# A change to a kernel

A Trainium2 kernel in Tile. Each change is traced through the code before it is run; then its result is given, and at the end why.

## The inputs

From the reference program:

~~~python
D_MODEL = 1024
BATCH = 1
SEQ = 512
DEPTH = 1
CHUNK = 64
EPS = 1e-6
A_HEADS = 8
A_DK = 128
A_DV = 256
CONV_W = 4
B_HEADS = 4
B_DK = 256
B_DV = 512
ROPE_BASE = 10000.0
D_FF = 4 * D_MODEL
A_QK = A_HEADS * A_DK
A_V = A_HEADS * A_DV
B_QK = B_HEADS * B_DK
B_V = B_HEADS * B_DV
IN_SIZES = (A_QK, A_QK, A_V, A_V, A_HEADS, A_HEADS, B_QK, B_QK, B_V, B_V, D_MODEL, D_MODEL)
D_IN = sum(IN_SIZES)
kernel_name = "hybrid_gdn_retention_sandwich_block"
_drawn_inputs = setup_inputs
def setup_inputs(seed: int = 0) -> dict:
    key = jax.random.key(seed)
    ks = jax.random.split(key, 16)
    L = DEPTH
    def nrm(k, shape, fan_in):
        return jax.random.normal(k, shape, jnp.float32) * fan_in ** -0.5
    def gain(k, shape):
        return 1.0 + 0.05 * jax.random.normal(k, shape, jnp.float32)
    x = jax.random.normal(ks[0], (BATCH, SEQ, D_MODEL), jnp.float32)
    dt = jnp.exp(jax.random.uniform(ks[8], (L, A_HEADS), jnp.float32,
                                    minval=math.log(1e-3), maxval=math.log(1e-1)))
    dt_bias = dt + jnp.log(-jnp.expm1(-dt))
    a_log = jnp.log(jax.random.uniform(ks[9], (L, A_HEADS), jnp.float32, minval=1.0, maxval=16.0))
    return {
        "x": x,
        "norm_mix_pre": gain(ks[1], (L, D_MODEL)),
        "norm_mix_post": gain(ks[2], (L, D_MODEL)),
        "norm_mlp_pre": gain(ks[3], (L, D_MODEL)),
        "norm_mlp_post": gain(ks[4], (L, D_MODEL)),
        "w_in": nrm(ks[5], (L, D_MODEL, D_IN), D_MODEL),
        "conv_a": nrm(ks[6], (L, CONV_W, 2 * A_QK + A_V), CONV_W),
        "a_log": a_log,
        "dt_bias": dt_bias,
        "norm_a": gain(ks[7], (L, A_DV)),
        "norm_b": gain(ks[10], (L, B_V)),
        "w_br_a": nrm(ks[11], (L, A_V, D_MODEL), A_V),
        "w_br_b": nrm(ks[12], (L, B_V, D_MODEL), B_V),
        "w_out": nrm(ks[13], (L, D_MODEL, D_MODEL), D_MODEL),
        "w_up": nrm(ks[14], (L, D_MODEL, D_FF), D_MODEL),
        "w_down": nrm(ks[15], (L, D_FF, D_MODEL), D_FF),
    }
def setup_inputs(seed=0):
    import zlib
    import numpy as np
    out = dict(_drawn_inputs(seed))
    spreads = {}
    factors = {}
    for name, (base, spread) in spreads.items():
        noise = np.random.default_rng([zlib.crc32(name.encode()), seed]).standard_normal(out[name].shape)
        drawn = base * np.exp(spread * noise) if base else spread * noise
        out[name] = __import__('jax').numpy.asarray(drawn.astype(out[name].dtype))
    for name, factor in factors.items():
        out[name] = (out[name] * factor).astype(out[name].dtype)
    return out
~~~

## The kernel

This version passes the check below. Parts that the changes do not touch are left out, as marked.

~~~python
import itertools
from contextlib import ExitStack
import numpy as np
import concourse.bass as bass
import concourse.tile as tile
from concourse import mybir
from concourse._compat import with_exitstack
F32 = mybir.dt.float32
F32R = mybir.dt.float32r
I32 = mybir.dt.int32
BF16 = mybir.dt.bfloat16
AF = mybir.ActivationFunctionType
# ... lines 13 to 15 left out
P = 128
T = 512
D = 1024
# ... lines 19 to 38 left out
    same = (s // 64) == (t // 64)
# ... lines 40 to 52 left out
def hybrid_block_kernel(ctx: ExitStack, tc: tile.TileContext, a: dict, out: bass.AP):
# ... lines 54 to 67 left out
    sm = ctx.enter_context(tc.tile_pool(name="sm", bufs=2))
# ... lines 69 to 81 left out
    def weights(src, k0, nk, c0, ncols, keep=None, paced=True):
# ... lines 83 to 86 left out
        load = nc.sync.dma_start(
            raw[:, :n].rearrange("p (k c) -> p k c", k=nk),
            src[k0 * P : (k0 + nk) * P, c0 : c0 + ncols].rearrange("(k p) c -> p k c", p=P),
        )
        pace(load)
        with ExitStack() as behind:
            for mark in marks if i < 9 else ():
                behind.enter_context(tc.issue_after(mark.ins))
            return split_weights(raw, n, nk, keep, ahead[0] if i >= 6 else 0)
    latest = [None]
    def pace(load):
# ... lines 98 to 107 left out
        with tc.issue_after(load.ins):
# ... lines 109 to 115 left out
    def add_block():
        dst, src, _ = later_adds.pop(0)
        tc.keep_in_program_order(nc.gpsimd.dma_start(dst, src, accum_op=ALU.add))
# ... lines 119 to 253 left out
    def token_product(quarters, tokens=(0, 1)):
        pinned = []
        def product(pss, x, ks, wts, first):
            wh, wl = wts
            xh, xl = quarters[x]
            for t in tokens:
                tt = slice(t * P, (t + 1) * P)
                for kk in range(2):
                    k = 2 * ks + kk
                    lhs, rhs = (xh[:, k, tt], xl[:, k, tt]), (wh[:, kk, :], wl[:, kk, :])
                    tick(1536)
                    for i in range(3):
                        m = nc.tensor.matmul(
                            pss[t], lhs[i // 2], rhs[i % 2],
                            start=first and k + i == 0, stop=k + i == 5, skip_group_check=not first,
                        )
                        if pinned:
                            tc.keep_in_program_order(m)
                        pinned.append(m)
        return product
    def feature_major(src, xs, c0, ncols, kts, krow0=0, keeps=None, kept=None):
        nf = ncols // P
        pss = [psm.tile([P, xs[0].shape[2]], F32, tag="mm", name="mm") for _ in range(nf)]
        step = 1024 // ncols
        for k0 in range(0, kts, step):
            i = k0 // step
            if keeps is None or i not in kept:
                got = weights(src, krow0 + k0, step, c0, ncols, keeps and keeps[i])
                if keeps:
                    kept[i] = got
            wh, wl = kept[i] if keeps else got
            for f in range(nf):
                fs = slice(f * P, (f + 1) * P)
                for kk in range(step):
                    kt = k0 + kk
                    mm3(
                        pss[f],
                        (wh[:, kk, fs], wl[:, kk, fs]),
                        (xs[0][:, kt, :], xs[1][:, kt, :]),
                        kt == 0,
                        kt == kts - 1,
                    )
        return pss
    def token_major(src, lhs, c0, kts, krow0=0):
        pss = [psm.tile([P, T], F32, tag="mm", name="mm") for _ in range(4)]
        for k0 in range(0, kts, 2):
            wh, wl = weights(src, krow0 + k0, 2, c0, 512)
            for t in range(4):
                tt = slice(t * P, (t + 1) * P)
                for kk in range(2):
                    kt = k0 + kk
                    mm3(
                        pss[t],
                        [x[:, tt] for x in lhs(kt)],
                        (wh[:, kk, :], wl[:, kk, :]),
                        kt == 0,
                        kt == kts - 1,
                    )
        return pss
    def x_tile(kt):
        return [x[:, kt, :] for x in xs]
    def rsqrt(xv, n, name):
        yi = sm.tile([P, n], I32, tag=f"rs_i{n}", name="rs_i")
        y = sm.tile([P, n], F32, tag=f"rs_{name}", name="rs_y")
        t = sm.tile([P, n], F32, tag=f"rs_t{n}", name="rs_t")
        nc.vector.tensor_scalar(yi, xv.bitcast(I32), 1, None, ALU.logical_shift_right)
        nc.vector.tensor_scalar(y.bitcast(I32), yi, -1, 1597463007, ALU.mult, ALU.add)
        for _ in range(3):
            nc.vector.scalar_tensor_tensor(t, y, -0.5, y, ALU.mult, ALU.mult)
            nc.vector.tensor_tensor(t, t, xv, ALU.mult)
            nc.vector.scalar_tensor_tensor(y, t, 1.5, y, ALU.add, ALU.mult)
        return y
    def split_from(ps, hi, lo, scale):
        nc.scalar.activation(hi, ps, AF.Copy, scale=scale)
        nc.vector.scalar_tensor_tensor(lo, ps, scale, hi, ALU.mult, ALU.subtract)
    cmat = cp.tile([P, 2 * P], F32, name="cmat")
    ident, tri = cmat[:, 0:P], cmat[:, P : 2 * P]
    ab = cp.tile([P, 16], F32, name="ab")
    ones = cp.tile([P, P], F32, name="ones")
    vecs = cp.tile([P, 18], F32, name="vecs")
    convw = cp.tile([P, P], F32, name="convw")
    na, nb = vecs[:, 0:2], vecs[:, 2:18]
    def transpose(ps, src):
        nc.tensor.transpose(ps, src, ident)
    xs = [act.tile([P, 8, T], F32R, tag="actT", name="actT") for _ in range(2)]
    eg = cp.tile([P, 4, 8], F32, name="eg")
    neg_eg = cp.tile([P, 4, 8], F32, name="neg_eg")
# ... lines 341 to 356 stand in the diff
    def rows_to_features(xn, t, dst):
        tt = slice(t * P, (t + 1) * P)
        for half in range(2):
            ps = psx.tile([P, 4, P], F32, tag="dl", name="tr", bufs=3)
            for kk in range(4):
                k = half * 4 + kk
                transpose(ps[:, kk, :], xn[:, k * P : (k + 1) * P])
            ks = slice(half * 4, half * 4 + 4)
            nc.scalar.copy(dst[0][:, ks, tt], ps)
            nc.vector.tensor_tensor(dst[1][:, ks, tt], ps, dst[0][:, ks, tt], ALU.subtract)
    forms = ExitStack()
    pf = forms.enter_context(tc.tile_pool(name="pf", bufs=1))
    class Halves:
        def __init__(self, n, tiles):
            self.n, self.tiles = n, tiles
        def __getitem__(self, key):
            p, n, *rest = key
            i = (n.start if isinstance(n, slice) else n) // self.n
            o = i * self.n
            n = slice(n.start - o, n.stop - o) if isinstance(n, slice) else n - o
            return self.tiles[i][(p, n, *rest)]
    def two_halves(pool, name, tag, n, width):
        return Halves(n, [
            pf.tile([P, 2048], F32, tag=tag, name=name)[:, : n * width].rearrange("p (n w) -> p n w", n=n),
            pool.tile([P, n, width], F32, name=name),
        ])
    delta_rule = ExitStack()
    pa = delta_rule.enter_context(tc.tile_pool(name="pa", bufs=1))
    kf = two_halves(pa, "kf", "f0", 4, T)
    kd = two_halves(pa, "kd", "f1", 12, P)
    rt = two_halves(pa, "rt", "f2", 16, P)
    rinv = pa.tile([P, 32], F32, name="rinv")
    br = pa.tile([P, 32], F32, name="br")
    brd = pa.tile([P, 32], F32, name="brd")
    for i in range(2):
        nc.gpsimd.memset(rt.tiles[i], 0.0)
    with tc.tile_pool(name="xp", bufs=2) as xp:
        warm = xp.tile([P, T], BF16, name="warm", bufs=1)
        nc.vector.memset(warm, 0.0)
        nc.vector.memset(ones, 1.0)
        first = xp.tile([1, 1], F32, name="first", bufs=1)
        nc.scalar.activation(first, ones[0:1, 0:1], AF.Sqrt)
        nc.scalar.dma_start(cmat[:, 0:P], a["c_mat"][:, 0:P])
        nrow = xp.tile([8, P], F32, name="nrow", bufs=1)
        nc.scalar.dma_start(nrow, a["norm_mix_pre"][0].rearrange("(k c) -> k c", c=P))
        pw = psm.tile([P, T], F32, tag="mm", name="warm")
        def keep_warm(n):
            for _ in range(n):
                tc.keep_in_program_order(nc.tensor.matmul(pw, warm[:, 0:P], warm, start=True, stop=True))
        k_acc = cp.tile([P, 4, D], F32R, tag="acc", name="keep")
        kept = [(k_acc[:, 2 * i, :], k_acc[:, 2 * i + 1, :]) for i in range(2)]
        for _ in range(2):
            w = act.tile([P, 2, D], F32R, tag="og", name="keep")
            kept.append((w[:, 0, :], w[:, 1, :]))
        xts, raws = [], []
        for pair in range(2):
            for t in (2 * pair, 2 * pair + 1):
                xt = xp.tile([P, D], F32, tag="x", name="x", bufs=4)
                nc.sync.dma_start(xt, x_d[t * P : (t + 1) * P, :])
                xts.append(xt)
            for j in (2 * pair, 2 * pair + 1):
                raw = xp.tile([P, 1024], F32, tag="kraw", name="kraw", bufs=4)
                nc.sync.dma_start(
                    raw.rearrange("p (k c) -> p k c", k=2),
                    w_in[2 * j * P : (2 * j + 2) * P, OFF_KA : OFF_KA + 512].rearrange("(k p) c -> p k c", p=P),
                )
                raws.append(raw)
                next(loads)
        pin = tc.keep_in_program_order
        keep_warm(8)
        wf = xp.tile([P, 8], F32, name="wf", bufs=1)
        pv = psx.tile([P, 4, P], F32, tag="dl", name="tr", bufs=3)
        pin(nc.tensor.transpose(pv[:, 0, 0:8], nrow, ident[0:8, 0:8]))
        pin(nc.vector.tensor_copy(wf, pv[:, 0, 0:8]))
        keep_warm(10)
        def squares(t):
            v = xp.tile([P, 1], F32, tag="xv", name="xv")
            junk = xp.tile([P, D], BF16, tag="junk", name="junk")
            pin(nc.scalar.activation(junk, xts[t], AF.Square, accum_out=v))
            return v
        def rstd(v, into=None):
            pin(nc.vector.tensor_scalar(v, v, -0.5 / D, -0.5 * EPS, ALU.mult, ALU.add))
            return root_of_minus_half(v, (lambda ins: into.append(pin(ins))) if into is not None else pin)
# ... lines 440 to 505 left out
        with tc.issue_after(later_in.ins):
# ... lines 507 to 526 left out
        with ExitStack() as behind:
            for mark in marks:
                behind.enter_context(tc.issue_after(mark.ins))
# ... lines 530 to 568 left out
    class Clock:
# ... lines 570 to 573 left out
        def matmul(self, *args, **kwargs):
            m = tc.keep_in_program_order(nc.tensor.matmul(*args, **kwargs))
# ... lines 576 to 581 left out
        def transpose(self, ps, src, by=None):
            tc.keep_in_program_order(nc.tensor.transpose(ps, src, ident if by is None else by))
            self.now += 0.109
        def vector(self, us, after=0.0):
# ... lines 586 to 590 left out
        def done(self, name, after=0.0):
            self.events[name] = self.now + after
        def start(self, chain, after=0.0):
# ... lines 594 to 598 left out
        def step(self, item):
            try:
                w = next(item[1])
                item[0] = w if isinstance(w, str) else self.now + w
            except StopIteration:
                self.chains.remove(item)
        def run(self, fillers):
            fillers = list(fillers)
            current = None
            while True:
                due = [c for c in self.chains if self.ready(c[0]) <= self.now]
                if due:
                    self.step(min(due, key=lambda c: self.ready(c[0])))
# ... lines 612 to 634 left out
    def product_features(src, xs, c0, ncols, kts, krow0, finish):
        nf = ncols // P
        pss = [psm.tile([P, T], F32, tag="mm", name="mm") for _ in range(nf)]
        step = 1024 // ncols
        for k0 in range(0, kts, step):
            clock.vector(1.2)
            wh, wl = weights(src, krow0 + k0, step, c0, ncols)
            for f in range(nf):
                fs = slice(f * P, (f + 1) * P)
                for kk in range(step):
# ... lines 645 to 650 left out
                    if kk + 1 < step:
                        yield
                if k0 + step == kts:
                    finish(f, pss[f])
                yield
    def product_tokens(src, c0, kts, finish):
        pss = [psm.tile([P, T], F32, tag="mm", name="mm") for _ in range(4)]
        for k0 in range(0, kts, 2):
            clock.vector(1.2)
            wh, wl = weights(src, k0, 2, c0, 512)
# ... lines 661 to 681 left out
    def small_chain():
# ... lines 683 to 693 left out
        with tc.high_priority(SMALL_PRIO):
# ... lines 695 to 707 left out
            tc.keep_in_program_order(nc.scalar.activation(ea, ab[:, 0:8], AF.Exp))
# ... lines 709 to 733 left out
        for g4 in range(2):
            gb = pa2.tile([P, 16, P], F32, tag="vt", name="gb", bufs=2)
            rows = g_d[16 * g4 : 16 * g4 + 16].rearrange("n t -> (n t)")
            nc.gpsimd.dma_start(gb.rearrange("p n t -> p (n t)"), rows.partition_broadcast(P))
# ... lines 738 to 748 left out
            clock.done(f"decay{g4}", DECAY_US + 5 * g4)
# ... lines 750 to 760 left out
    class Rows2:
        def __init__(self, parts):
            self.parts = parts
        def __getitem__(self, key):
            p, t, cs = key
            return self.parts[t // 2][p, t % 2, cs]
    class Rows:
        def __init__(self, rows, feature):
            self.rows, self.feature = rows, feature
        def __call__(self, t):
            return self.rows(t)
    def conv_silu(ps, ch, y, th=None):
        def tap(j):
            return convw[:, j * 32 + ch : j * 32 + ch + 1]
        with tc.high_priority(CONV_PRIO):
# ... lines 776 to 779 left out
            if th is None:
                with tc.issue_after(exps[-1].ins):
# ... lines 782 to 790 left out
    def sum_squares(pt, dst):
        for c in range(4):
            junk = sm.tile([P, 480], BF16, tag="junk", name="junk", bufs=1)[:, :P]
# ... lines 794 to 819 left out
    def ya_filler(g2):
        def make():
# ... lines 822 to 847 left out
            clock.done(f"ya{g2}")
        return make
    with delta_rule:
        mt = acc_tile = None
        ssks = [pa2.tile([P, 16], F32, name=f"ssk{g4}") for g4 in range(2)]
        def key_tile(h, ps, th=None):
# ... lines 854 to 859 left out
            clock.done(f"key{h}", TOK_US)
        def keys_chain(g4):
# ... lines 862 to 891 left out
            clock.done(f"mt{g4}")
        rn_all = []
        def base_inverse():
# ... lines 895 to 939 left out
            clock.done("inverse", INV_US)
        def double_blocks():
# ... lines 942 to 987 left out
            clock.done("doubled")
        vts, qfs, rqs, rows_of, ogs, zzs = {}, {}, {}, {}, {}, {}
        def value_chain(g2, f, pss):
# ... lines 991 to 994 left out
            early = g2 < 2 and f % 2
            if not early:
                yield from clock.bank()
            pt = to_tokens(vt[:, f].rearrange("p c n -> p (c n)"), chain_bank if early else token_bank)
            if not early:
# ... lines 1000 to 1005 left out
            clock.done(f"v{g2}{f}", clock.vector(0.7, 0.2) + VT_US)
        def query_chain(g2, pss):
# ... lines 1008 to 1014 left out
            for hh in range(2):
# ... lines 1016 to 1020 left out
                for c in range(4):
                    cs = slice(c * P, (c + 1) * P)
                    clock.matmul(pk[:, c, :], kf[:, h, cs], qf[:, hh, cs], start=True, stop=True)
# ... lines 1024 to 1030 left out
            clock.done(f"q{g2}")
# ... lines 1032 to 1050 left out
        def gate_filler(g2):
            def make():
                zz = zzs[g2] = pa2.tile([P, 4, T], F32, tag="zz", name="zz")
                def finish(t, ps):
                    with tc.issue_after(exps[-1].ins):
                        nc.scalar.activation(zz[:, t, :], ps, AF.Silu)
                yield from product_tokens(w_in, OFF_ZA + g2 * 512, 8, finish)
                clock.done(f"z{g2}", 1.0)
            return make
        def late_gates_filler():
# ... lines 1061 to 1117 left out
            clock.done("z2", 2.0)
# ... lines 1119 to 1123 left out
            clock.done("z3", 2.0)
        def recurrence(g2):
# ... lines 1126 to 1129 left out
            for c in range(4):
                cs = slice(c * P, (c + 1) * P)
                nn = [4 * (h0 + hh) + c for hh in range(2)]
                vx = vt[:, :, c, :]
                hs = [slice(0, 2), slice(2, 4)]
                if c:
                    ks = chain_bank()
                    for hh in range(2):
                        clock.matmul(ks[:, hs[hh], :], kf[:, h0 + hh, cs], state[:, hs[hh], :], start=True, stop=True)
                    with tc.high_priority(REC_PRIO):
                        for hh in range(2):
                            nc.vector.scalar_tensor_tensor(
                                vx[:, hs[hh], :], ks[:, hs[hh], :], neg_eg[:, c, h0 + hh : h0 + hh + 1], vx[:, hs[hh], :],
# ... lines 1143 to 1146 left out
                    for hh in range(2):
                        clock.matmul(qs[:, hs[hh], :], qf[:, hh, cs], state[:, hs[hh], :], start=True, stop=True)
                    yield KS_US - (clock.now - t1)
                px = chain_bank()
                for hh in range(2):
                    clock.matmul(px[:, hs[hh], :], rt[:, nn[hh], :], vx[:, hs[hh], :], start=True, stop=True)
                vn = pa2.tile([P, 4, P], F32, tag="vn", name="vn")
                with tc.high_priority(REC_PRIO):
                    for w, scale in ((vx, brd), (vn, br))[c == 3 :]:
                        for hh in range(2):
                            nc.scalar.activation(w[:, hs[hh], :], px[:, hs[hh], :], AF.Copy, scale=scale[:, nn[hh] : nn[hh] + 1])
                yield PX_US
                if c < 3:
                    pc = chain_bank()
                    for hh in range(2):
                        clock.matmul(pc[:, hs[hh], :], kd[:, 3 * (h0 + hh) + c, :], vx[:, hs[hh], :], start=True, stop=True)
                    with tc.high_priority(REC_PRIO):
                        if c:
                            for hh in range(2):
                                nc.vector.scalar_tensor_tensor(
                                    state[:, hs[hh], :], state[:, hs[hh], :], egl[:, c, h0 + hh : h0 + hh + 1], pc[:, hs[hh], :],
# ... lines 1168 to 1172 left out
                if c:
                    with tc.high_priority(OUT_PRIO):
                        for hh in range(2):
                            nc.scalar.activation(
                                vx[:, hs[hh], :], qs[:, hs[hh], :], AF.Copy, scale=eg[:, c, h0 + hh : h0 + hh + 1]
                            )
                po = chain_bank()
                for hh in range(2):
                    clock.matmul(po[:, hs[hh], :], dall[:, nn[hh], :], vn[:, hs[hh], :], start=True, stop=True)
# ... lines 1182 to 1186 left out
                for hh in range(2):
                    junk = sm.tile([P, 480], BF16, tag="junk", name="junk", bufs=1)[:, :256].rearrange("p (a n) -> p a n", a=2)
                    nc.scalar.activation(
                        junk, vx[:, hs[hh], :], AF.Square, accum_out=sso[:, 4 * hh + c : 4 * hh + c + 1]
# ... lines 1191 to 1199 left out
        def gate_chain(g2):
# ... lines 1201 to 1211 left out
            clock.done(f"gate{g2}")
# ... lines 1213 to 1229 left out
            clock.done(f"og{g2}")
# ... lines 1231 to 1267 left out
        for step in first_keys_filler():
            while any(clock.ready(c[0]) <= clock.now for c in clock.chains):
                clock.step(next(c for c in clock.chains if clock.ready(c[0]) <= clock.now))
# ... lines 1271 to 1299 left out
    with tc.tile_pool(name="pb", bufs=1) as pb_:
# ... lines 1301 to 1333 left out
        def scores(h, rows):
# ... lines 1335 to 1337 left out
            og = features(h - 1, rows) if rows else None
# ... lines 1339 to 1346 left out
            done = 0
            for i in range(4):
# ... lines 1349 to 1363 left out
                sh, sl = sall[:, done : done + n2], sall[:, done + n2 : done + 2 * n2]
                done += 2 * n2
# ... lines 1366 to 1369 left out
        def features(h, rows):
            return gated_features(rows, lambda f: nb[:, 4 * h + f : 4 * h + f + 1])
        def outputs(h, scs):
# ... lines 1373 to 1381 left out
            ss = pb_.tile([P, 4], F32, tag="oss", name="oss")
            for j in range(4):
# ... lines 1384 to 1394 left out
                nc.scalar.activation(tmp("osq"), ps, AF.Square, accum_out=ss[:, j : j + 1])
            v = pb_.tile([P, 4], F32, tag="ov", name="ov")
            nc.vector.tensor_scalar(v, ss, 1.0 / 512, EPS, ALU.mult, ALU.add)
            rstd = rsqrt(v, 4, "b")
            for t in range(4):
                nc.scalar.mul(o[:, t, :], o[:, t, :], rstd[:, t : t + 1])
# ... lines 1401 to 1411 left out
        rows = None
        for h in range(4):
            scs, og = scores(h, rows)
# ... lines 1415 to 1432 left out
            rows = outputs(h, scs)
        og = features(3, rows)
# ... lines 1435 to 1439 left out
        def gate_b(t, half, src):
            hs = slice(half * 512, half * 512 + 512)
            tb = gates[t // 2][:, t % 2, hs]
# ... lines 1443 to 1447 left out
            nc.vector.tensor_tensor(m, m, ya[t // 2][:, t % 2, hs], ALU.add)
# ... lines 1449 to 1457 left out
        for pair in (1, 0):
            pss = [[psm.tile([P, T], F32, tag="mm", name="mm") for _ in range(2)] for _ in range(2)]
            for i in range(2):
                t = 2 * pair + i
                tt = slice(t * P, (t + 1) * P)
                for half in range(2):
                    hs = slice(half * 512, half * 512 + 512)
                    for kt in range(4):
                        mm3(
                            pss[i][half], [o[:, kt, tt] for o in og], [w[:, 0, hs] for w in kept[kt]], kt == 0, kt == 3
                        )
                    m = gates[pair][:, i, hs]
                    total = pss[i][half]
                    if t < 2:
                        rest, total = ya[t // 2][:, t % 2, hs], acc_rows(t, half)
# ... lines 1473 to 1485 left out
    with tc.tile_pool(name="pm", bufs=1) as pm:
        rows_in = []
        def broadcast_row(vec, tag):
            w = pm.tile([P, D], F32, tag=tag, name=tag)
# ... lines 1490 to 1494 left out
        hn = [pm.tile([P, 8, T], F32R, tag=f"hn{i}", name="hn") for i in range(2)]
        def row_tiles(src, lhs, krow0, keeps, done, order):
            kept = {}
            for tiles in order:
                pss = [[psm.tile([P, T], F32, tag="mm", name="mm") for _ in range(2)] for _ in tiles]
                def product(i, half, kt):
                    wh, wl = kept[kt]
                    hs = slice(half * 512, half * 512 + 512)
                    mm3(pss[i][half], lhs(kt, tiles[i]), (wh[:, 0, hs], wl[:, 0, hs]), kt == 0, kt == 7)
                if len(tiles) == 2:
                    for kt in range(8):
                        if kt == 6 and len(raw_pools) == 1:
                            raw_pools.append((pm, "raw"))
# ... lines 1508 to 1515 left out
                for i, t in enumerate(tiles):
                    done(t, pss[i])
        hss = [slice(half * 512, half * 512 + 512) for half in range(2)]
        def norm_halves(parts):
            ss = sm.tile([P, 2], F32, tag="nh_s", name="nh_s")
            v = sm.tile([P, 2], F32, tag="nh_v", name="nh_v")
            for half, (p, then) in enumerate(parts):
                junk = pm.tile([P, 512], BF16, tag="junk", name="junk")
                nc.scalar.activation(junk, p, AF.Square, accum_out=ss[:, half : half + 1])
                then(half)
            nc.vector.tensor_scalar(v[:, 0:1], ss[:, 0:1], -0.5 / D, -0.5 * EPS, ALU.mult, ALU.add)
            nc.vector.scalar_tensor_tensor(v[:, 1:2], ss[:, 1:2], -0.5 / D, v[:, 0:1], ALU.mult, ALU.add)
            return root_of_minus_half(v[:, 1:2])
        def add_normed(t, parts, w, order=(0, 1)):
            fw = pm.tile([P, D], F32, tag="ym", name="fw", bufs=4)
            def weigh(i):
                half = order[i]
                nc.vector.tensor_tensor(fw[:, hss[half]], parts[half], w[:, hss[half]], ALU.mult)
            y = norm_halves([(parts[half], weigh) for half in order])
            for half in range(2):
                x = x2[:, t, hss[half]]
                nc.vector.scalar_tensor_tensor(x, fw[:, hss[half]], y, x, ALU.mult, ALU.add)
            return fw
# ... lines 1539 to 1548 left out
        def s4_keep():
            return [halves(pm.tile([P, 4, T], F32R, tag="s4", name="keep"))]
        def mix_done(t, ps):
            xn = add_normed(t, ps, wpost)
            y = norm_halves([(x2[:, t, hs], lambda half: None) for hs in hss])
            for half in range(2):
                hs = hss[half]
                nc.vector.scalar_tensor_tensor(xn[:, hs], x2[:, t, hs], y, wmlp[:, hs], ALU.mult, ALU.mult)
            rows_to_features(xn, t, hn)
        keeps = [None] * 3 + og_keeps() + s4_keep() + four_keeps(pm, "r4")
# ... lines 1559 to 1576 left out
        class Squares:
            def __init__(self, grp):
                self.r = pm.tile([P, 2, 2, 4, 256], F32, tag="r4", name="r4")
                og = [act.tile([P, 2, 4, 256], F32R, tag="og", name="ffq") for _ in range(2)]
                a2 = act.tile([P, 2, 2, 4, 256], F32R, tag="actT", name="ffq")
                self.a2 = a2
                self.dst = {
                    "11": [og[0][:, 0], og[0][:, 1]],
                    "12": [a2[:, 0, 0], a2[:, 1, 0]],
                    "22": [a2[:, 0, 1], a2[:, 1, 1]],
                }
                s23 = act.tile([P, 2, 2, 4, 256], F32R, tag="actT", name="ffq")
                s4 = pm.tile([P, 2, 4, 256], F32R, tag="s4", name="ffq")
                for i, s in enumerate((og[1], s23[:, 0], s23[:, 1], s4)):
                    self.dst[f"s{i + 1}"] = [s[:, 0], s[:, 1]]
            def fs(self, name, f):
                return [w[:, f : f + 2, :] for w in self.dst[name]]
            def take(self, kh, f, ps, th=None):
                r = self.r[:, kh, :, f, :]
                if th is not None:
                    square_relu(ps, r[:, th], None if th else [w[:, f, :] for w in self.dst["11"]])
                elif kh:
                    square_relu(
                        ps.rearrange("p (h t) -> p h t", h=2), r, [self.a2[:, i, :, f, :] for i in range(2)]
                    )
                else:
                    square_relu(ps.rearrange("p (h t) -> p h t", h=2), r, None)
                    split(r[:, 0], [w[:, f, :] for w in self.dst["11"]])
            def first_sums(self, f):
                fs = slice(f, f + 2)
                r11, r21, r22 = self.r[:, 0, 0, fs, :], self.r[:, 0, 1, fs, :], self.r[:, 1, 1, fs, :]
                nc.vector.tensor_tensor(r22, r21, r22, ALU.subtract)
                nc.vector.tensor_tensor(r21, r11, r21, ALU.subtract)
                nc.vector.tensor_tensor(r11, r22, r11, ALU.subtract)
                self.sums_mark = split(r11, self.fs("s2", f))[0]
            def other_sums(self, f, last):
                r, fs = self.r[:, :, :, f : f + 2, :], lambda name: self.fs(name, f)
                for name in ("s1", "s4", "s3") if last else ("s1", "s3", "s4"):
                    if name == "s4":
                        nc.vector.tensor_tensor(r[:, 1, 0], r[:, 1, 0], r[:, 0, 0], ALU.add)
                    split(r[:, int(name != "s3"), int(name != "s4")], fs(name))
        def seven_down(grp, x):
            src = w_down[grp * D : (grp + 1) * D, :]
            plain, summed = block_products(src, down_sums[grp], token_product(x))
            def add(th, ch, parts, op=ALU.add, new=False, prio=400):
                with tc.high_priority(prio):
                    for t in range(2):
                        dst = facc[:, 2 * th + t, hss[ch]]
                        if not new or grp:
                            nc.vector.tensor_tensor(dst, dst, parts[t], op)
                        elif op is ALU.add:
                            nc.scalar.copy(dst, parts[t])
                        else:
                            nc.scalar.mul(dst, parts[t], -1.0)
            a = bank(psx)
            plain(a, "11", 0, 0, True)
            add(0, 0, a, new=True, prio=100)
            b = bank(psm)
            plain(b, "12", 1, 0, True)
            add(0, 0, b, prio=0)
            c = bank(psm)
            def s1():
                summed(c, "s1", 1, True)
                add(1, 1, c, new=True)
            def s2():
                summed(a, "s2", 2, False)
                add(0, 1, a, ALU.subtract, new=True)
            def s3():
                summed(a, "s3", 3, False)
                add(1, 1, a, ALU.subtract)
            for step in (s1, s2) if grp == 3 else (s2, s1, s3):
                step()
            plain(c, "s4", 1, 512, False)
            add(0, 1, c, prio=0)
            if grp < 3:
                summed(a, "22", 4, False)
                add(1, 0, a, new=True)
                return
            early = []
            for t in range(2):
# ... lines 1657 to 1663 stand in the diff
                kept = pm.tile([P, 8, T], F32R, tag=f"hn{i // 4}", name="keep").rearrange("p k t -> p (k t)")
                for ks in range(2):
                    hi, lo = (kept[:, 1024 * h : 1024 * h + 1024] for h in (2 * ks, 2 * ks + 1))
                    ws[name, ks] = split_weights(down_sums[3].raw(i, ks), 1024, 2, (hi, lo))
            r, q = [Finish(2 + t) for t in range(2)]
            full, cols = slice(0, 512), (slice(0, 256), slice(256, 512))
            def last(t, c, pss, name, first):
                for ks in range(2):
                    wts = [w[:, :, c] for w in ws[name, ks]]
                    token_product(x, (t,))(pss, name, ks, wts, first)
            def add(t, c, ps, half, op=ALU.add):
                dst = facc[:, 2 + t, hss[half]][:, c]
                return nc.vector.tensor_tensor(dst, dst, ps[:, c], op)
            pin = tc.keep_in_program_order
            last(0, full, a, "s3", False)
            with tc.high_priority(400):
                add(0, full, a[0], 1, ALU.subtract)
                add(0, full, a[0], 0)
            r.columns(512, 512)
# ... lines 1683 to 1699 stand in the diff
            last(1, cols[1], (None, e[:, cols[1]]), "22", True)
# ... lines 1701 to 1724 stand in the diff
                return nc.vector.tensor_tensor(self.fw[:, cs], facc[:, self.t, cs], wpost[:, cs], ALU.mult)
            def mean(self):
                i, v = self.done, self.v
                s, self.done = self.ss[:, i : i + 1], i + 1
                if i:
                    return nc.vector.scalar_tensor_tensor(
                        v[:, i : i + 1], s, -0.5 / D, v[:, i - 1 : i], ALU.mult, ALU.add
                    )
                return nc.vector.tensor_scalar(v[:, 0:1], s, -0.5 / D, -0.5 * EPS, ALU.mult, ALU.add)
            def columns(self, c0, n):
# ... lines 1735 to 1745 stand in the diff
                pin(nc.vector.scalar_tensor_tensor(x, self.fw[:, cs], self.y, x, ALU.mult, ALU.add))
                eng.dma_start(self.rows[:, cs], x)
        up_keeps, kept = four_keeps(pm, "facc") + four_keeps(act, "actT"), {}
        for grp in range(4):
            sq = Squares(grp)
            for th in (None,) if grp else (1, 0):
                tt = slice(0, T) if th is None else slice(256 * th, 256 * th + 256)
                pss = feature_major(
                    w_up, [h[:, :, tt] for h in hn], grp * 1024, 512, 8, 0, None if grp else up_keeps, kept
                )
                for f in range(4):
                    sq.take(0, f, pss[f], th)
            if not grp:
                facc = pm.tile([P, 4, D], F32, tag="facc", name="facc")
            for f in (0, 2):
                pss = feature_major(w_up, hn, grp * 1024 + 512 + f * P, 256, 8)
                with tc.high_priority(150):
                    for i in range(2):
                        sq.take(1, f + i, pss[i])
                    sq.first_sums(f)
                sq.other_sums(f, grp == 3)
            if grp == 2:
                for t in range(2):
                    with tc.issue_after(latest[0].ins):
                        nc.sync.dma_start(out[0, t * P : (t + 1) * P, :], x2[:, t, :])
            seven_down(grp, sq.dst)
_INS = [
    "x", "norm_mix_pre", "norm_mix_post", "norm_mlp_pre", "norm_mlp_post", "w_in", "conv_a", "a_log",
    "dt_bias", "norm_a", "norm_b", "w_br_a", "w_br_b", "w_out", "w_up", "w_down",
]
def kernel(**inputs):
    import concourse.bacc as _bacc
    from concourse.bass_utils import run_bass_kernel_spmd as _run
    nc = _bacc.Bacc("TRN2", target_bir_lowering=False, num_devices=1)
    given = {name: np.ascontiguousarray(inputs[name]) for name in _INS}
    given.update(shape_constants())
    arrays, aps = {}, {}
    for name, v in given.items():
        arrays[f"in_{name}_dram"] = v
        aps[name] = nc.dram_tensor(
            f"in_{name}_dram", v.shape, mybir.dt.from_np(v.dtype), kind="ExternalInput"
        ).ap()
    out = nc.dram_tensor("out_0_dram", (1, T, D), F32, kind="ExternalOutput").ap()
    with tile.TileContext(nc) as tc:
        hybrid_block_kernel(tc, aps, out)
    r = _run(nc, [arrays], core_ids=[0])
    return r.results[0]["out_0_dram"]
~~~

## The check

Each version is built for the chip and then run in the instruction-level simulator with its race detector on. The run must end, and the outputs must be finite and agree with the reference within bounds. A version can fail by a data race, a semaphore race, a deadlock, NaN or inf, wrong values, a read of memory that it has not written, or a refusal by the build. The simulator fills memory that was never written with NaN and refuses most reads of bytes that still belong to an earlier tile. Tile gives a tile its slot at its first write; tiles of one tag take their slots in the order in which the code first writes them, while other ready work may be reordered; a deadlock over slots is found when the kernel is built. The race detector takes semaphore waits and drains, with what follows from them, as order. Queue order serves between TensorE's matmuls and transposes, except in the row-tile case below; on another engine it does not order a compute instruction's write after an earlier compute instruction's read, whatever the distance. It also counts as data races, when nothing orders them, two engines on one PSUM bank and 32-partition quadrant, reads included; two matmuls from different row tiles of one tiling mode into one bank and quadrant; and two Pool instructions in which different Q7 cores both read or both write the same 16 partitions, the cores being counted from each operand's start partition. A wait on an engine's compute instruction covers its earlier compute instructions. Most reads of SBUF or PSUM bytes last written under another tensor's name are refused, padding included.

## Change 1, to the kernel above

~~~diff
--- before.py
+++ after.py
@@ -341,16 +341,16 @@
     egl = cp.tile([P, 4, 8], F32, name="egl")
     beta = cp.tile([P, 4, 8], F32, name="beta")
     neg_g = cp.tile([P, 4, 8], F32, name="neg_g")
-    def root_steps(v):
-        y, t = (sm.tile([P, 1], F32, tag=n, name=n) for n in ("nr_y", "nr_t"))
+    def root_steps(v, pool=None):
+        y, t = ((pool or sm).tile([P, 1], F32, tag=n, name=n, bufs=4 if pool else 2) for n in ("nr_y", "nr_t"))
         return y, (
             lambda: nc.scalar.activation(y, v, AF.Sqrt, scale=-2.0),
             lambda: nc.vector.reciprocal(y, y),
             lambda: nc.vector.scalar_tensor_tensor(t, y, y, v, ALU.mult, ALU.mult),
             lambda: nc.vector.scalar_tensor_tensor(y, t, 1.5, y, ALU.add, ALU.mult),
         )
-    def root_of_minus_half(v, pin=lambda ins: ins):
-        y, steps = root_steps(v)
+    def root_of_minus_half(v, pin=lambda ins: ins, pool=None):
+        y, steps = root_steps(v, pool)
         for step in steps:
             pin(step())
         return y
@@ -1657,7 +1657,7 @@
                 rows = Finish(t)
                 for half in range(2):
                     rows.columns(512 * half, 512)
-                rows.y = root_of_minus_half(rows.v[:, 1:2])
+                rows.y = root_of_minus_half(rows.v[:, 1:2], pool=pm)
                 early.append(rows)
             ws = {}
             for name, i in (("s3", 3), ("22", 4)):
@@ -1683,17 +1683,20 @@
             d = psm.tile([P, T], F32, tag="mm", name="mm")
             last(0, full, (d, None), "22", True)
             pin(add(0, full, d, 0))
-            early[0].store_sums()
+            early[0].store_sum(0)
             pin(r.square(0, 512))
             pin(r.weigh(0, 512))
             pin(r.mean())
-            r.y = root_of_minus_half(r.v[:, 1:2], pin)
-            early[1].store_sums()
+            r.y = root_of_minus_half(r.v[:, 1:2], pin, pm)
+            early[0].store_sum(512)
+            r.store(512, 512, nc.sync, pin)
             last(1, full, a, "s3", False)
             pin(add(1, full, a[1], 1, ALU.subtract))
             pin(add(1, cols[1], a[1], 0))
             pin(q.square(512, 512))
-            r.store(512, 512, nc.sync, pin)
+            for c0 in (0, 512):
+                early[1].store_sum(c0)
+            r.store(0, 512, nc.sync, pin)
             pin(q.weigh(512, 512))
             pin(q.mean())
             e = psm.tile([P, T], F32, tag="mm", name="mm")
@@ -1701,24 +1704,27 @@
             last(1, cols[0], (None, a[1][:, cols[0]]), "22", False)
             pin(add(1, cols[1], e, 0))
             pin(q.square(256, 256))
+            pin(add(1, cols[0], a[1], 0))
+            pin(q.square(0, 256))
             pin(q.weigh(256, 256))
             pin(q.mean())
-            r.store(0, 512, nc.sync, pin)
-            pin(add(1, cols[0], a[1], 0))
-            pin(q.square(0, 256))
+            pin(q.mean())
+            q.y, steps = root_steps(q.v[:, 2:3], pm)
+            pin(steps[0]())
             pin(q.weigh(0, 256))
-            pin(q.mean())
-            q.y = root_of_minus_half(q.v[:, 2:3], pin)
+            for step in steps[1:]:
+                pin(step())
             for c0, n, eng in ((512, 512, nc.scalar), (256, 256, nc.sync), (0, 256, nc.scalar)):
                 q.store(c0, n, eng, pin)
         class Finish:
             def __init__(self, t):
                 self.t, self.fw = t, pm.tile([P, D], F32, tag="ym", name="fw", bufs=4)
                 self.ss, self.v = (pm.tile([P, 3], F32, tag=n, name=n, bufs=4) for n in ("fi_s", "fi_v"))
-                self.done, self.rows = 0, out[0, t * P : (t + 1) * P, :]
+                self.done, self.squared, self.rows = 0, 0, out[0, t * P : (t + 1) * P, :]
             def square(self, c0, n):
                 junk = pm.tile([P, 512], BF16, tag="junk", name="junk")
-                f, s = facc[:, self.t, c0 : c0 + n], self.ss[:, self.done : self.done + 1]
+                f, s = facc[:, self.t, c0 : c0 + n], self.ss[:, self.squared : self.squared + 1]
+                self.squared += 1
                 return nc.scalar.activation(junk[:, :n], f, AF.Square, accum_out=s)
             def weigh(self, c0, n):
                 cs = slice(c0, c0 + n)
@@ -1735,11 +1741,11 @@
                 self.square(c0, n)
                 self.weigh(c0, n)
                 self.mean()
-            def store_sums(self):
-                for hs in hss:
-                    fw = self.fw[:, hs]
-                    tc.keep_in_program_order(nc.scalar.mul(fw, fw, self.y))
-                    nc.gpsimd.dma_start(self.rows[:, hs], fw, accum_op=ALU.add)
+            def store_sum(self, c0):
+                cs = slice(c0, c0 + 512)
+                fw = self.fw[:, cs]
+                tc.keep_in_program_order(nc.scalar.mul(fw, fw, self.y))
+                nc.gpsimd.dma_start(self.rows[:, cs], fw, accum_op=ALU.add)
             def store(self, c0, n, eng, pin):
                 cs = slice(c0, c0 + n)
                 x = x2[:, self.t, cs]
~~~

### Trace

1. Hunks, in order.
- Hunk 1: `root_steps` and `root_of_minus_half` gain `pool`. With a pool, tags `nr_y` and `nr_t` live there with bufs=4; otherwise in `sm` with bufs=2.
- Hunk 2: the two early `Finish` rows take their root in `pm`.
- Hunk 3: `store_sums` is cut into `store_sum(0)` and `store_sum(512)`. `r.y` goes to `pm`. `r.store(512, 512)` moves ahead of the product `last(1, full, a, "s3", False)`, early[1]'s stores move after `q.square(512, 512)`, and `r.store(0, 512)` moves up beside them.
- Hunk 4: the last add and square of q come before `q.weigh(256, 256)`. Two `q.mean()` calls follow each other, and `q.weigh(0, 256)` sits between the Sqrt and the reciprocal.
- Hunk 5: `Finish` gets a `squared` counter, used for the column of `ss`.
- Hunk 6: `store_sum(c0)` handles one 512-column half.

2. Hunk 1 signatures. The printed callers are `root_of_minus_half(v, (lambda ...) ... else pin)` in `rstd` and `root_of_minus_half(v[:, 1:2])` in `norm_halves`. Both leave pool as None, so `(pool or sm)` gives `sm` with bufs=2, and `sm` was opened with `bufs=2`, so the slot count there is the same. The new calls are `pool=pm` by keyword, and `(r.v[:, 1:2], pin, pm)`, which binds pin and pool in the declared order. `root_steps(q.v[:, 2:3], pm)` returns a tile and four lambdas. A caller of `root_steps` in omitted lines with one argument still binds.

3. Slots of `nr_y` in `pm`. Which tiles are made? early[0], early[1], r and q, all in the branch reached once, for grp == 3, since `if grp < 3: ... return` precedes it. That is four tiles on four slots, first written by the Sqrt of each in code order. `nr_t` likewise has four tiles. No fifth tile ever waits for a release.
 The question that matters: early[1].y is now read by `early[1].store_sum(c0)` after r.y has been written, and early[0].y is read by `store_sum(512)` after r.y. With two slots r.y would need early[0].y released, while the pinned mul that reads it follows in program order, a cycle. Here `bufs=4 if pool else 2` gives r and q slots of their own, so that cycle cannot form.

4. Space. Eight more [P, 1] float32 slots, padded to 32 bytes per partition each, add 256 bytes per partition in `pm`. The pool total needs omitted lines and cannot be formed; the growth is small.

5. The columns of `ss` and `v` for q, run by hand. Both are [P, 3] and both counters start at 0.
- `square(512, 512)`: ss[0], squared=1. `mean`: i=0, v[0] from ss[0], done=1.
- `square(256, 256)`: ss[1], squared=2.
- `square(0, 256)`: ss[2], squared=3.
- First `mean`: i=1, v[1] = ss[1]·(-0.5/D) + v[0], done=2.
- Second `mean`: i=2, v[2] = ss[2]·(-0.5/D) + v[1], done=3.
 The root reads `q.v[:, 2:3]`, the whole sum. With `done` as index both late squares would have gone to column 1; `self.squared += 1` is what separates them.

6. The same for the others. r: `columns(512, 512)` uses ss[0] and v[0]; `square(0, 512)` uses ss[1]; `mean` gives v[1]; the root reads `r.v[:, 1:2]`. The early rows: two `columns` calls give ss[0], ss[1] and v[1]. Every column read is written earlier, and no column is out of bounds.

7. Is `facc` complete when q squares it? `add(1, full, a[1], 1, SUBTRACT)` finishes columns 512 to 1023 before `q.square(512, 512)`. Columns 256 to 511 get `add(1, cols[1], a[1], 0)` and then `add(1, cols[1], e, 0)`, before `q.square(256, 256)`. Columns 0 to 255 get `add(1, cols[0], a[1], 0)`, which stands after `last(1, cols[0], (None, a[1][:, cols[0]]), "22", False)` and before `q.square(0, 256)`. The read of a[1] cols[1] still precedes the matmul into a[1] cols[0]. PSUM banks see the same order of TensorE write and VectorE read as before, and Tile serialises the two engines per bank.

8. `fw` before its readers. `r.store(512, 512)` reads fw columns 512 to 1023, weighed in `r.columns(512, 512)`. `r.store(0, 512)` reads what `r.weigh(0, 512)` wrote. For q, the three weighs at 512, 256 and 0 all come before the final store loop; `q.weigh(0, 256)` is after `pin(steps[0]())` but before the stores. r.y exists before both r stores, and q.y's four steps are complete through `for step in steps[1:]`, so the refinement order Sqrt, reciprocal, product, update holds.

9. Pinned order and a possible hang. On ScalarE the order is mul(early0, 0), r.square(0), Sqrt(r), mul(early0, 512), q.square(512), two muls of early[1], q.square(256), q.square(0), Sqrt(q). On VectorE it is the add from d, r.weigh, r.mean, three root steps, r.store(512), adds from a[1], r.store(0), q.weigh(512), q.mean, add from e, add cols[0], q.weigh(256), two means, q.weigh(0), root steps, q stores. Does a wait point forward? q.square(0, 256) needs the cols[0] add, which needs the matmuls; the means need the squares; Sqrt(q) needs v[2]. `q.weigh(0, 256)` needs only `facc` and `wpost`. Each dependency goes to an earlier line, so no loop closes. The `junk` slot (one buffer) is written only by ScalarE squares, in code order.

10. The output in DRAM. `store_sum(0)` and `store_sum(512)` accumulate into disjoint halves of `self.rows`, and early[0] and early[1] cover rows of t=0 and t=1. Those bytes were written by `nc.sync.dma_start(out[0, t * P : ...], x2[:, t, :])` at grp 2. The Trainium skill's DMA page warns that an accumulate reads and later writes its destination with nothing holding the bytes, so an earlier DMA's semaphore must be waited for; Tile records these DRAM accesses and emits the wait. Each half is still accumulated exactly once: early[0] at 0 and 512, early[1] through `for c0 in (0, 512)`. The accumulate stays on GpSimd, the engine that page requires for it.

11. In-place hazards. `nc.scalar.mul(fw, fw, self.y)` touches only its own half, so the first half's DMA reading fw columns 0 to 511 is undisturbed by the second mul. The store's `scalar_tensor_tensor` writes x2 for t = 2 or 3; the grp 2 DMAs read x2 for t = 0 and 1. All VectorE operands in the changed lines start at partition 0, so no two SBUF inputs there lie in different quadrants. The scalar operand y is [P, 1] float32 in SBUF, as legal from `pm` as from `sm`; same-engine reads after writes are ordered by Tile's semaphores.

12. Weighing. No fault was found in indices, slots, data order or coverage. The riskiest new access is the late read of early[0].y and early[1].y after r.y is written, and `bufs=4 if pool else 2` closes it. What remains is the unformed space total with 256 more bytes, and scheduler behaviour under omitted lines. The forecast is a pass.

Verdict before the run: it passes the check (chance of passing: 91 in 100).

### Result

The version passed the check.

## Why change 1 passed

A near version deadlocked:

~~~text
DeadlockException: Deadlock detected!
Tile nr_y_11068 (needed by I-11070, InstActivation from kernel.py::347) is waiting for a slot of tag 'nr_y' (without tag= or offset=, a tile's tag is its name) of pool 'sm' (bufs=2); all of that tag's slots are held by nr_y_10983, nr_y_11000.
If the tiles on a line above must be live at the same time, raise bufs= for their tag or give some of them another tag.
  line 1795, in kernel: with tile.TileContext(nc) as tc:
~~~

From that version to this one:

~~~diff
--- before.py
+++ after.py
@@ -342,6 +342,6 @@
     beta = cp.tile([P, 4, 8], F32, name="beta")
     neg_g = cp.tile([P, 4, 8], F32, name="neg_g")
-    def root_steps(v):
-        y, t = (sm.tile([P, 1], F32, tag=n, name=n) for n in ("nr_y", "nr_t"))
+    def root_steps(v, pool=None):
+        y, t = ((pool or sm).tile([P, 1], F32, tag=n, name=n, bufs=4 if pool else 2) for n in ("nr_y", "nr_t"))
         return y, (
             lambda: nc.scalar.activation(y, v, AF.Sqrt, scale=-2.0),
@@ -350,6 +350,6 @@
             lambda: nc.vector.scalar_tensor_tensor(y, t, 1.5, y, ALU.add, ALU.mult),
         )
-    def root_of_minus_half(v, pin=lambda ins: ins):
-        y, steps = root_steps(v)
+    def root_of_minus_half(v, pin=lambda ins: ins, pool=None):
+        y, steps = root_steps(v, pool)
         for step in steps:
             pin(step())
@@ -1658,5 +1658,5 @@
                 for half in range(2):
                     rows.columns(512 * half, 512)
-                rows.y = root_of_minus_half(rows.v[:, 1:2])
+                rows.y = root_of_minus_half(rows.v[:, 1:2], pool=pm)
                 early.append(rows)
             ws = {}
@@ -1688,5 +1688,5 @@
             pin(r.weigh(0, 512))
             pin(r.mean())
-            r.y = root_of_minus_half(r.v[:, 1:2], pin)
+            r.y = root_of_minus_half(r.v[:, 1:2], pin, pm)
             early[0].store_sum(512)
             r.store(512, 512, nc.sync, pin)
@@ -1710,5 +1710,5 @@
             pin(q.mean())
             pin(q.mean())
-            q.y, steps = root_steps(q.v[:, 2:3])
+            q.y, steps = root_steps(q.v[:, 2:3], pm)
             pin(steps[0]())
             pin(q.weigh(0, 256))
~~~

Risk: of the four root tiles in `pm`, three (early[0], early[1] and r) are live together; q's first write follows their last reads. `early[0].store_sum(512)` and both `early[1].store_sum(c0)` calls read the early `y` tiles in a pinned `nc.scalar.mul`, traced after r's root. r's Sqrt, also pinned on ScalarE, precedes them, so it can get its slot only if a third one exists.

`bufs=4 if pool else 2` with `pool=pm` supplies it: early[0], early[1], r and q make four tiles on four slots.

The near version kept all of them in `sm`. Its message says `nr_y_11068`, needed by an `InstActivation` of `root_steps`, waits while `nr_y_10983` and `nr_y_11000` hold both of that tag's slots in `sm` (bufs=2). These are likely r's tile and the two early ones; the message names ids, not rows. r's Sqrt waits for a release, the release waits for muls, and the muls are pinned behind that Sqrt.

The rule comes from the message and the stated Tile facts: a tile takes its slot at its first write and frees it only after its accessors. Before the change, `early[0].store_sums()` came ahead of r's root and `early[1].store_sums()` ahead of q's, so two slots sufficed.

On a chip. No chip run of this version is shown, and a pass in the simulator leaves that open.

The trace in hindsight. The forecast was right. Step 3 decided it: it posed the two-slot cycle and closed it with `bufs=4 if pool else 2`, and the near version's message bears that cycle out. Step 1 is false in its count: "Hunk 5: `Finish` gets a `squared` counter" and "Hunk 6: `store_sum(c0)`". The diff has five hunks; the counter stands in the fourth and `store_sum` in the fifth. Step 12 calls the read of early[1].y after r.y is written a new access, and the "now" of step 3 suggests the same; before the change `early[1].store_sums()` already stood after r's root, so only the late read of early[0].y is new. The recount of `ss` and `v` columns for q, r and the early rows agrees, as do eight slots of 32 bytes making 256. The pass settles step 4's open space total and step 12's doubt about scheduling for this build. Step 10's "Tile records these DRAM accesses and emits the wait" rested on general Tile behaviour; the printed code has no such wait.

To carry over. When a change moves the last reader of a small tagged tile behind the first write of a later tile of the same tag, with both pinned on one engine, count the tiles live together and compare with that tag's `bufs`.
